# Encoder with gated linear attention, grouped-query attention and convolutional feed-forward layers

A Trainium2 kernel in Tile, and a series of changes to it. Each change is traced through the code, then its result is given.

The kernel runs a bidirectional gated linear attention layer, a feed-forward block, an eight-head softmax attention layer and a second feed-forward block over 512 tokens, with the residual kept in the eight `x` tiles of pool `cp`. Most products split each F32 operand into an F32R high part and an F32R low part, and `mm3` accumulates three TensorE matmuls per product in one of eight PSUM banks. Most weights arrive by DMA in tiles of tag "raw", and `Weights` splits them into tags "wh" and "wl" just ahead of use. In `attention`, a loop over 32 blocks runs `scores` and `shares` for block t, `turn` for block t - 4 and `mix` for block t - 6 when it is odd-numbered, with pieces of other generators placed between them by `plan`. Slots of each tag, and the semaphores that order the engines, follow from the recorded accesses to each tile.

## The inputs

The reference program's inputs, by name, type and shape:

~~~text
x: float32 [1, 512, 1024]
norm_mix: float32 [2, 1024]
norm_ffn: float32 [2, 1024]
gla_w_in: float32 [1, 1024, 3104]
gla_w_gate_up_f: float32 [1, 16, 512]
gla_b_gate_f: float32 [1, 512]
gla_w_gate_up_b: float32 [1, 16, 512]
gla_b_gate_b: float32 [1, 512]
gla_norm: float32 [1, 256]
gla_w_out: float32 [1, 1024, 1024]
attn_w_qkv: float32 [1, 1024, 1536]
attn_q_norm: float32 [1, 128]
attn_k_norm: float32 [1, 128]
attn_w_out: float32 [1, 1024, 1024]
ffn_w_up: float32 [2, 1024, 5632]
ffn_w_conv: float32 [2, 3, 5632]
ffn_b_conv: float32 [2, 5632]
ffn_w_down: float32 [2, 2816, 1024]
~~~

## The kernel

This version passes the check below.

~~~python
import collections
from contextlib import ExitStack
import concourse.bass as bass
from concourse import mybir
from concourse._compat import with_exitstack
from concourse.masks import make_identity, make_lower_triangular
F32 = mybir.dt.float32
F32R = mybir.dt.float32r
U8 = mybir.dt.uint8
AF = mybir.ActivationFunctionType
ALU = mybir.AluOpType
P = 128
S = 512
D = 1024
KC = D // P
NT = S // P
EPS = 1e-6
GH, DK, DV = 4, 128, 256
CHUNK = 64
QH, HD = 8, 128
DFF = 2816
FC = DFF // P
SEG_BANKS = (("acc", "acc", "pt", "pt"), ("s", "s", "acc", "acc"), ("acc", "pt", "pt", "s"), ("s", "acc", "acc", "acc"))
GATE_STEPS, GATE_LAG = (0, 2, 5, 7, 10, 12, 15, 17), 2
LAGS = (4, 6)
Q_STEPS = {1: (0, (4,) * 4), 2: (4, (3, 3, 2, 2, 2, 2, 2)), 3: (11, (2,) * 8)}
Q_READY = {1: (4, (3, 3, 2, 1, 1, 0, 1)), 2: (11, (3, 2, 2, 1, 1, 1, 0, 1)), 3: (19, (3, 2, 2, 1, 1, 1, 0, 1))}
O_STEPS = (22, 23, 25, 27, 29, 31, 32, 33, 34, 35, 36, 37)
PC_NORM = 0
PC_BG = PC_NORM + 32
PC_QK = PC_BG + 8
PC_N = PC_QK + 4
@with_exitstack
def hybrid_encoder_kernel(
    ctx: ExitStack,
    tc,
    xT: bass.AP,
    par: bass.AP,
    conv: bass.AP,
    gla_norm: bass.AP,
    w_gate: bass.AP,
    rope: bass.AP,
    scan_mask: bass.AP,
    w_vg: bass.AP,
    w_r: bass.AP,
    w_kq: bass.AP,
    w_gout: bass.AP,
    w_akq: bass.AP,
    w_av: bass.AP,
    w_aout: bass.AP,
    w_up: bass.AP,
    w_down: bass.AP,
    out: bass.AP,
):
    nc = tc.nc
    pe, act, dve, pool, sync = nc.tensor, nc.scalar, nc.vector, nc.gpsimd, nc.sync
    mm = pe.matmul
    cp = ctx.enter_context(tc.tile_pool(name="cp", bufs=1))
    sp = ctx.enter_context(tc.tile_pool(name="sp", bufs=1))
    pp = ctx.enter_context(tc.tile_pool(name="pp", bufs=1, space=bass.MemoryType.PSUM))
    uid = [0]
    def nm(s):
        uid[0] += 1
        return f"{s}{uid[0]}"
    PS = {"acc": 3, "s": 2, "pt": 2, "po": 1}
    def bank(tag, n):
        return pp.tile([P, S], F32, tag=tag, bufs=PS[tag], name=nm(n))
    def pair(tag, bufs, dt, n):
        return sp.tile([P, 2 * S], dt, tag=tag, bufs=bufs, name=nm(n))
    def big(dt, n):
        return pair("g", 22, dt, n)
    def tmp(tag, n, w=S):
        return sp.tile([P, w], F32, tag=tag, bufs={"u": 4, "t": 6, "sq": 3}[tag], name=nm(n))
    def tiny(w, n, tag="tiny"):
        return sp.tile([P, 8], F32, tag=tag, bufs={"tiny": 36, "tiny2": 4}[tag], name=nm(n))[:, :w]
    x = [cp.tile([P, S], F32, name=f"x{c}") for c in range(KC)]
    prm = cp.tile([P, PC_N], F32, name="prm")
    class Weights:
        def __init__(self):
            self.todo, self.made, self.raw, self.by_dma, self.pending = [], {}, {}, [], []
        def add(self, src):
            for i in range(src.shape[0]):
                self.todo += [(src, i, 0), (src, i, 1)]
        def make(self, key):
            src, i, h = key
            if h == 0 and (id(src), i) not in self.raw:
                t = sp.tile([P, 4 * S], F32, tag="raw", bufs=2, name=nm("raw"))
                sync.dma_start(t, src[i])
                self.raw[id(src), i] = t
            r = self.raw[id(src), i][:, h * 2 * S : (h + 1) * 2 * S]
            hi, lo = pair("wh", 3, F32R, "wh"), pair("wl", 3, F32R, "wl")
            if any(src is a and i < n for a, n in self.by_dma):
                act.activation(hi, r, AF.Copy)
                act.activation(lo, r, AF.Copy, scale=-1.0)
                self.pending.append((lo, r))
            else:
                self.split(hi, lo, r, 2 if src is w_vg and i < 2 else 1, src is w_vg and i == 0 and h == 0)
            self.made[id(src), i, h] = (hi, lo)
        def flush(self):
            for lo, r in self.pending:
                pool.dma_start(lo.bitcast(F32), r, accum_op=ALU.add)
            self.pending = []
        def split(self, hi, lo, r, pieces, first):
            n = 2 * S // pieces
            for q in range(pieces):
                sl = slice(q * n, (q + 1) * n)
                if first and q == 0:
                    dve.tensor_copy(hi[:, sl], r[:, sl])
                else:
                    act.activation(hi[:, sl], r[:, sl], AF.Copy)
                dve.tensor_tensor(lo[:, sl], r[:, sl], hi[:, sl].bitcast(F32), ALU.subtract)
        def half(self, src, n):
            key = (id(src), n // 2, n % 2)
            self.flush()
            while key not in self.made:
                self.make(self.todo.pop(0))
            if self.todo:
                self.make(self.todo.pop(0))
            return self.made.pop(key)
    W = Weights()
    up = [w_up[i] for i in range(2)]
    down = [w_down[i] for i in range(2)]
    for a in (w_vg, w_kq, w_gout, up[0], down[0]):
        W.add(a)
    qk_order = [w_akq[i : i + 1] for i in range(w_akq.shape[0])]
    for a in qk_order[:2] + [w_av] + qk_order[2:] + [w_aout, up[1], down[1]]:
        W.add(a)
    W.by_dma += [(a, 1) for a in qk_order + [w_av]] + [(w_aout, 2)]
    act.dma_start(prm, par)
    raw = [sp.tile([P, 4 * S], F32, tag="raw", bufs=2, name=f"first{i}") for i in range(2)]
    for c in range(KC):
        sync.dma_start(x[c], xT[c * P : (c + 1) * P, :])
        r = slice((c % 4) * S, (c % 4 + 1) * S)
        sync.dma_start(raw[c // 4][:, r], w_vg[c // 4, :, r])
        W.raw[id(w_vg), c // 4] = raw[c // 4]
    ident = cp.tile([P, P], F32, name="ident")
    make_identity(nc, ident)
    two = tmp("u", "two")
    dve.memset(two[:, :P], 2.0 ** -5)
    dve.memset(two[:, P : 2 * P], -(2.0 ** -5))
    warm = bank("po", "warm")
    for i in range(7):
        mm(warm[:, :P], two[:, :P], two[:, P : 2 * P], start=i in (0, 3), stop=i in (2, 6))
    halfneg = cp.tile([P, 8], F32, name="halfneg")
    dve.tensor_copy(halfneg, warm[:, :8])
    ones = cp.tile([P, 1], F32, name="ones")
    dve.memset(ones, 1.0 / D)
    bd = cp.tile([P, 2], F32, name="bd")
    dve.memset(bd, 0.0)
    dve.memset(bd[0:64, 0:1], 1.0 / HD)
    dve.memset(bd[64:128, 1:2], 1.0 / HD)
    def rsqrt_eps(src, w, n, scale=None, tag="tiny"):
        t = tiny(w, n, tag)
        if scale is None:
            dve.tensor_scalar(t, src, EPS, None, ALU.add)
        else:
            dve.tensor_scalar(t, src, scale, EPS, ALU.mult, ALU.add)
        r = tiny(w, n, tag)
        pool.tensor_tensor(r, t, halfneg[:, :w], ALU.pow)
        return r
    def bcast_rows(cols):
        ps = bank("po", "bc")
        for j in range(NT):
            pe.transpose(ps[:, j * P : (j + 1) * P], cols[j], ident)
        return ps
    class Norm:
        def __init__(self, idx):
            self.idx = idx
            self.ss = None
            self.hl = [None] * KC
            self.done = 0
        def chunk(self, c, late=False):
            self.high(c)
            self.low(c)
            if not late:
                self.square(c)
        def weight(self, c):
            return prm[:, PC_NORM + self.idx * KC + c : PC_NORM + self.idx * KC + c + 1]
        def high(self, c):
            t = pair("xhl", 8, F32R, "xhl")
            act.activation(t[:, :S], x[c], AF.Copy, scale=self.weight(c))
            self.hl[c] = (t[:, :S], t[:, S:])
        def low(self, c):
            hi, lo = self.hl[c]
            dve.scalar_tensor_tensor(lo, x[c], self.weight(c), hi.bitcast(F32), ALU.mult, ALU.subtract)
        def square(self, c):
            q = tmp("sq", "sq")
            act.activation(q, x[c], AF.Square)
            if self.ss is None:
                self.ss = q
            else:
                dve.tensor_tensor(self.ss, self.ss, q, ALU.add)
            self.done += 1
        def tokens(self):
            assert self.done == KC
            ps = bank("po", "ms")
            for j in range(NT):
                mm(ps[:, j : j + 1], self.ss[:, j * P : (j + 1) * P], ones, start=True, stop=True)
            self.ms = ps[:, :NT]
            r = rsqrt_eps(self.ms, NT, "rtok")
            self.rtok = cp.tile([P, NT], F32, name=nm("rtok"))
            dve.tensor_copy(self.rtok, r)
        def rows(self):
            b = bcast_rows([self.rtok[:, j : j + 1].to_broadcast([P, P]) for j in range(NT)])
            self.R = sp.tile([P, S], F32, tag="R", bufs=1, name=nm("R"))
            dve.tensor_copy(self.R, b)
    def mm3(ps, wh, wl, mh, ml, start, stop):
        mm(ps, wh, mh, start=start, stop=False)
        mm(ps, wh, ml, start=False, stop=False)
        mm(ps, wl, mh, start=False, stop=stop)
    def feature_steps(wh, wl, hl, ps):
        for k in range(KC):
            sl = slice(k * P, (k + 1) * P)
            mm3(ps, wh[:, sl], wl[:, sl], *hl[k], k == 0, k == KC - 1)
            if k == 2:
                W.flush()
            yield
    def feature_tile(*a):
        for _ in feature_steps(*a):
            pass
    def token_steps(src, i0, hl, ps, width, per_half):
        for hf in range(KC // per_half):
            wh, wl = W.half(src, i0 + hf)
            for kk in range(per_half):
                k = hf * per_half + kk
                sl = slice(kk * width, (kk + 1) * width)
                js = [slice(j * P, (j + 1) * P) for j in range(NT)]
                todo = [(j, i) for j in range(NT) for i in range(3)]
                if src is w_vg and i0 + k < 2:
                    todo.sort(key=lambda a: a[1])
                for j, i in todo:
                    mm(ps[j][:, :width], hl[k][i == 2][:, js[j]], (wl if i == 1 else wh)[:, sl],
                       start=k == 0 and i == 0, stop=k == KC - 1 and i == 2)
                if kk == 1:
                    W.flush()
                yield
    def token_tiles(*a):
        for _ in token_steps(*a):
            pass
    def out_steps(src, hl, nxt):
        pss, ws = {}, {}
        def part(ng, ks):
            if ng not in pss:
                pss[ng] = [bank("s" if ng % 2 else "acc", "op") for _ in range(2)]
            for k in ks:
                hf, kk = divmod(k, 4)
                if (ng, hf) not in ws:
                    ws[ng, hf] = W.half(src, ng * 2 + hf)
                wh, wl = ws[ng, hf]
                for i, (wt, mv) in enumerate(((wh, hl[k][0]), (wh, hl[k][1]), (wl, hl[k][0]))):
                    for n in range(2):
                        sl = slice((kk * 2 + n) * P, (kk * 2 + n + 1) * P)
                        mm(pss[ng][n], wt[:, sl], mv, start=k == 0 and i == 0, stop=k == KC - 1 and i == 2)
                W.flush()
                yield
        def end(ng):
            for n in range(2):
                c = ng * 2 + n
                dve.tensor_tensor(x[c], x[c], pss[ng][n], ALU.add)
                nxt.chunk(c)
        yield from part(0, range(6))
        yield from part(1, range(6))
        for ng in range(2):
            yield from part(ng, (6, 7))
            end(ng)
        for ng in (2, 3):
            yield from part(ng, range(KC))
            end(ng)
    def gla(norm, nxt):
        norm.high(0)
        W.make(W.todo.pop(0))
        norm.low(0)
        for c in range(1, KC):
            norm.chunk(c, late=True)
        gc = big(F32, "gconst")
        mfull = gc[:, 0 : S + 1]
        gnw = gc[:, 640 : 640 + DV]
        v = [big(F32, "v") for _ in range(NT)]
        g = [big(F32, "g") for _ in range(NT)]
        def seg(i, between=None):
            ps = [bank(tag, "vg") for tag in SEG_BANKS[i]]
            for n, _ in enumerate(token_steps(w_vg, i * 4, norm.hl, ps, S, 2)):
                if between is not None:
                    between(n)
            return ps
        def seg_out(ps, dst, h):
            for j in range(NT):
                o = dst[j][:, h * S : (h + 1) * S]
                r = norm.rtok[:, j : j + 1]
                dve.tensor_scalar(o, ps[j], r, None, ALU.mult)
        ps = seg(0)
        for c in range(KC):
            norm.square(c)
        norm.tokens()
        seg_out(ps, v, 0)
        sync.dma_start(mfull, scan_mask)
        sync.dma_start(gnw, gla_norm)
        smask = cp.tile([P, P], U8, name="smask")
        tri = gc[:, 896 : 896 + P]
        make_lower_triangular(nc, tri, val=1.0, diag=False)
        dve.tensor_copy(smask, tri)
        cw = cp.tile([P, 2 * 2 * FC * 4], F32, name="cw")
        rraw = sp.tile([P, KC * 32], F32, tag="sq", bufs=3, name="rraw")
        sync.dma_start(rraw, w_r)
        rw = pair("wh", 3, F32R, "rw")
        rv = rraw.rearrange("p (k o c) -> p k o c", k=KC, o=1)
        rw4 = rw.rearrange("p (k o c) -> p k o c", k=KC, o=4)
        act.activation(rw4[:, :, 0:3, :], rv.to_broadcast([P, KC, 3, 32]), AF.Copy)
        dve.tensor_tensor(rw4[:, :, 3:4, :], rv, rw4[:, :, 0:1, :].bitcast(F32), ALU.subtract)
        graw = sp.tile([P, 4 * S], F32, tag="raw", bufs=2, name="graw")
        for i in range(4):
            sync.dma_start(graw[i * 32 : (i + 1) * 32, : 2 * S], w_gate)
        gst = big(F32R, "gst")
        act.activation(gst, graw[:, : 2 * S], AF.Copy)
        pool.tensor_tensor(gst[64:96, :], graw[64:96, : 2 * S], gst[64:96, :].bitcast(F32), ALU.subtract)
        rp = bank("acc", "rp")
        for k in range(KC):
            for i in range(2):
                mm(rp, rw[:, k * P : (k + 1) * P], norm.hl[k][i], start=k == 0 and i == 0, stop=k == KC - 1 and i == 1)
        norm.rows()
        rf = tmp("u", "rf")
        dve.tensor_tensor(rf, rp, norm.R, ALU.mult)
        rst = sp.tile([P, S], F32R, tag="u", bufs=4, name="rst")
        act.activation(rst, rf, AF.Copy)
        dve.tensor_tensor(rst[32:64, :], rf[32:64, :], rst[32:64, :].bitcast(F32), ALU.subtract)
        EK, FK = {}, {}
        act.preload_act_table_set("natural_log_exp_and_others")
        def gate(n):
            h, d = divmod(n, 2)
            z = bank("po", "z")
            col = (d * GH + h) * P
            mm(z, gst[:, col : col + P], rst, start=True, stop=True)
            b = prm[:, PC_BG + d * GH + h : PC_BG + d * GH + h + 1]
            a = tmp("u", "ga")
            act.activation(a, z, AF.Abs, bias=b)
            m = tmp("u", "gm")
            dve.tensor_scalar(m, z, b, 0.0, ALU.add, ALU.min)
            act.activation(a, a, AF.Exp, scale=-1.0)
            act.activation(a, a, AF.Ln, bias=1.0)
            pool.tensor_tensor(m, m, a, ALU.subtract)
            yield
            a3 = a.rearrange("p (s t) -> p s t", t=P)
            fk, t1 = tiny(4, "fk"), tiny(4, "t1")
            if d == 0:
                dve.tensor_tensor_scan(a, mfull[:, 0:S], m, 0.0, ALU.mult, ALU.add)
                first, second, halves = a[:, 63::P], a[:, 127::P], a3[:, :, :CHUNK]
                here, there = slice(0, 3), slice(1, 4)
            else:
                dve.tensor_tensor_scan(a[:, ::-1], mfull[:, 1 : S + 1][:, ::-1], m[:, ::-1], 0.0,
                                       ALU.mult, ALU.add)
                first, second, halves = a[:, 64::P], a[:, 0::P], a3[:, :, CHUNK:]
                here, there = slice(1, 4), slice(0, 3)
            dve.tensor_copy(t1, first)
            dve.tensor_tensor(fk[:, here], second[:, here], t1[:, there], ALU.add)
            dve.tensor_tensor(halves, halves, t1.rearrange("p (s o) -> p s o", o=1).to_broadcast([P, NT, CHUNK]),
                              ALU.subtract)
            e = big(F32, "ek")
            act.activation(e[:, :S], a, AF.Exp, scale=1.0 / 16)
            act.activation(e[:, S:], a, AF.Exp, scale=-1.0 / 16)
            act.activation(fk[:, here], fk[:, here], AF.Exp, scale=1.0 / 16)
            EK[h, d], FK[h, d] = e, fk
        gates = [gate(n) for n in range(2 * GH)]
        def beside(n):
            for lag in (GATE_LAG, 0):
                if n - lag in GATE_STEPS:
                    next(gates[GATE_STEPS.index(n - lag)], None)
        seg_out(seg(1, beside), v, 1)
        seg_out(seg(2, lambda n: beside(KC + n)), g, 0)
        seg_out(seg(3, lambda n: beside(2 * KC + n)), g, 1)
        oh = [None] * KC
        def proj(h):
            kqt = big(F32, "kq")
            tag = "acc" if h else "pt"
            psk = bank(tag, "k")
            feature_tile(*W.half(w_kq, 2 * h), norm.hl, psk)
            dve.tensor_tensor(kqt[:, S:], psk, norm.R, ALU.mult)
            psq = bank(tag, "q")
            feature_tile(*W.half(w_kq, 2 * h + 1), norm.hl, psq)
            dve.scalar_tensor_tensor(kqt[:, :S], psq, DK ** -0.5, norm.R, ALU.mult, ALU.mult)
            return kqt
        def core(h, kqt, then):
            ends = big(F32, "end")
            ends = [ends[:, :S], ends[:, S:]]
            for d in range(2):
                e, f = EK[h, d], ends[d]
                dve.tensor_tensor(e[:, S:], e[:, S:], kqt[:, S:], ALU.mult)
                dve.tensor_tensor(e[:, :S], e[:, :S], kqt[:, :S], ALU.mult)
                sup = slice(0, 3) if d == 0 else slice(1, 4)
                v3 = lambda t: t.rearrange("p (s t) -> p s t", t=P)[:, sup, :]
                pool.tensor_tensor(v3(f), v3(e[:, S:]), FK[h, d][:, sup].rearrange("p (s o) -> p s o", o=1)
                                   .to_broadcast([P, 3, P]), ALU.mult)
            orders, keys = ([0, 1, 2], [3, 2, 1]), []
            for d, order in enumerate(orders):
                kt = bank("pt", "kt")
                for i, s in enumerate(order):
                    pe.transpose(kt[:, i * P : (i + 1) * P], ends[d][:, s * P : (s + 1) * P], ident)
                kts = tmp("t", "kts")
                act.activation(kts[:, : 3 * P], kt[:, : 3 * P], AF.Copy)
                keys.append(kts)
            at = tmp("t", "at")
            banks = []
            for d in range(2):
                e = EK[h, d]
                b = bank("acc" if h == GH - 1 else "s", "in")
                for s in range(NT):
                    o = s * P
                    mm(b[:, o : o + P], e[:, S + o : S + o + P], e[:, o : o + P], start=True, stop=True)
                banks.append(b)
            act.activation(at, banks[0], AF.Copy)
            def upper():
                dve.copy_predicated(at3, msk, banks[1].rearrange("p (s c) -> p s c", c=P))
            at3 = at.rearrange("p (s c) -> p s c", c=P)
            msk = smask.rearrange("p (o c) -> p o c", o=1).to_broadcast([P, NT, P])
            st = {}
            hs = slice(h * DV, (h + 1) * DV)
            for d, order in enumerate(orders):
                kts = keys[d]
                sa = tmp("t", "sa")
                sb = tmp("t", "sb") if d == 0 else st["b"]
                st["b"] = sb
                step = 1 if d == 0 else -1
                kv = bank("acc", "kv")
                kv2 = bank("po", "kv2")
                place = [kv[:, :DV], kv[:, DV:], kv2[:, :DV]]
                slot = [sa[:, :DV], sa[:, DV:], sb[:, d * DV : (d + 1) * DV]]
                for i, s in enumerate(order):
                    mm(place[i], kts[:, i * P : (i + 1) * P], v[s][:, hs], start=True, stop=True)
                act.activation(slot[0], place[0], AF.Copy)
                for i in (1, 2):
                    last = dve.scalar_tensor_tensor(slot[i], slot[i - 1], FK[h, d][:, order[i] : order[i] + 1],
                                                    place[i], ALU.mult, ALU.add)
                for i, s in enumerate(order):
                    st[d, s + step] = slot[i]
                if d == 0:
                    with tc.issue_after(last.ins) if h == GH - 1 else ExitStack():
                        upper()
            if then is not None:
                then()
            oss = tiny(4, "oss")
            og = []
            for s in range(NT):
                if s % 2 == 0:
                    bo = bank("s", "o")
                po = bo[:, (s % 2) * DV : (s % 2 + 1) * DV]
                parts = [(at[:, s * P : (s + 1) * P], v[s][:, hs])]
                for d in range(2):
                    if (d, s) in st:
                        parts.append((EK[h, d][:, s * P : (s + 1) * P], st[d, s]))
                for i, (l, r) in enumerate(parts):
                    mm(po, l, r, start=i == 0, stop=i == len(parts) - 1)
                og.append(po)
            for s in range(NT):
                junk = tmp("sq", "junk", DV)
                act.activation(junk, og[s], AF.Square, accum_out=oss[:, s : s + 1])
            ors = rsqrt_eps(oss, NT, "ors", 1.0 / DV)
            for s in range(NT):
                dve.scalar_tensor_tensor(g[s][:, hs], og[s], ors[:, s : s + 1], g[s][:, hs], ALU.mult, ALU.mult)
        def tail(h):
            for c in (2 * h, 2 * h + 1):
                tp = bank("pt", "tp")
                for s in range(NT):
                    pe.transpose(tp[:, s * P : (s + 1) * P], g[s][:, c * P : (c + 1) * P], ident)
                t = pair("xhl", 8, F32R, "oT")
                act.activation(t[:, :S], tp, AF.Copy)
                dve.tensor_tensor(t[:, S:], tp, t[:, :S].bitcast(F32), ALU.subtract)
                oh[c] = (t[:, :S], t[:, S:])
        kqt = proj(0)
        for j in range(NT):
            act.activation(g[j], g[j], AF.Silu)
            pool.tensor_tensor(g[j].rearrange("p (h c) -> p h c", c=DV), g[j].rearrange("p (h c) -> p h c", c=DV),
                               gnw.rearrange("p (o c) -> p o c", o=1).to_broadcast([P, GH, DV]), ALU.mult)
        for h in range(GH):
            nxtk = proj(h + 1) if h + 1 < GH else None
            core(h, kqt, (lambda: tail(h - 1)) if h else None)
            kqt = nxtk
        sync.dma_start(cw, conv)
        osteps = out_steps(w_gout, oh, nxt)
        for _ in range(12):
            next(osteps)
        tail(GH - 1)
        for _ in osteps:
            pass
        return cw
    def ffn(layer, norm, cw, nxt):
        hl = []
        for m in range(FC):
            res, pss = [], []
            for t in range(2):
                ps = bank("s" if t else "acc", "up")
                feature_tile(*W.half(up[layer], 2 * m + t), norm.hl, ps)
                pss.append(ps)
                if m == 0 and t == 0:
                    norm.tokens()
                elif m == 0:
                    norm.rows()
            for t in range(2):
                ps = pss[t]
                cc = ((layer * 2 + t) * FC + m) * 4
                w = lambda i: cw[:, cc + i : cc + i + 1]
                u = tmp("u", "u")
                dve.tensor_tensor(u, ps, norm.R, ALU.mult)
                y = tmp("t", "y")
                act.activation(y, u, AF.Identity, scale=w(1), bias=w(3))
                dve.scalar_tensor_tensor(y[:, 1:], u[:, : S - 1], w(0), y[:, 1:], ALU.mult, ALU.add)
                dve.scalar_tensor_tensor(y[:, : S - 1], u[:, 1:], w(2), y[:, : S - 1], ALU.mult, ALU.add)
                res.append(y)
            act.activation(res[1], res[1], AF.Silu)
            dve.tensor_tensor(res[0], res[0], res[1], ALU.mult)
            t = big(F32R, "gu")
            act.activation(t[:, :S], res[0], AF.Copy)
            dve.tensor_tensor(t[:, S:], res[0], t[:, :S].bitcast(F32), ALU.subtract)
            hl.append((t[:, :S], t[:, S:]))
        cur, last = None, []
        for c in range(KC):
            ps = bank("acc", "dn")
            for k in range(FC):
                u = c * FC + k
                if u % 8 == 0:
                    cur = W.half(down[layer], u // 8)
                sl = slice((u % 8) * P, (u % 8 + 1) * P)
                if nxt is None and c == KC - 1 and k >= FC - 2:
                    last.append((cur[0][:, sl], cur[1][:, sl], *hl[k]))
                    continue
                mm3(ps, cur[0][:, sl], cur[1][:, sl], *hl[k], k == 0, k == FC - 1)
            for cols in (slice(0, S // 2), slice(S // 2, S)):
                for i, (wh, wl, mh, ml) in enumerate(last):
                    mm3(ps[:, cols], wh, wl, mh[:, cols], ml[:, cols], False, cols.stop == S and i == len(last) - 1)
            if nxt is not None or c < KC - 1:
                dve.tensor_tensor(x[c], x[c], ps, ALU.add)
                if nxt is not None:
                    nxt.chunk(c)
                else:
                    sync.dma_start(out[c * P : (c + 1) * P, :], x[c])
            else:
                for sl, queue in ((slice(0, S // 2), sync), (slice(S // 2, S), act)):
                    dve.tensor_tensor(x[c][:, sl], x[c][:, sl], ps[:, sl], ALU.add)
                    queue.dma_start(out[c * P : (c + 1) * P, sl], x[c][:, sl])
    def attention(norm, nxt):
        act.preload_act_table_set("natural_log_exp_and_others")
        cs = big(F32, "rope")
        sync.dma_start(cs, rope)
        cos, sin = cs[:, :S], cs[:, S:]
        eps = cp.tile([P, 2 * NT], F32, name="eps")
        eps = {1.0: eps[:, :NT], float(HD): eps[:, NT:]}
        by_block = lambda a: a.rearrange("p (j o) -> p j o", o=1).to_broadcast([P, NT, 2])
        by_two = lambda a: a.rearrange("p (j e) -> p j e", e=2)
        def scale_tok(sq, by, keep):
            ps = bank("pt", "hs")
            for j in range(NT):
                mm(ps[:, 2 * j : 2 * j + 2], sq[:, j * P : (j + 1) * P], bd, start=True, stop=True)
            t = tiny(8, "hs", "tiny2")
            dve.scalar_tensor_tensor(by_two(t), by_two(ps[:, :8]), by, by_block(eps[by]), ALU.mult, ALU.add)
            o = cp.tile([P, 8], F32, name=nm(keep))
            pool.tensor_tensor(o, t, halfneg, ALU.pow)
            return o
        def roped(i, wcol, by, keep, tag="acc"):
            pa, pb = bank(tag, "A"), bank(tag, "B")
            yield from feature_steps(*W.half(qk_order[i], 0), norm.hl, pa)
            yield from feature_steps(*W.half(qk_order[i], 1), norm.hl, pb)
            qa, qb = tmp("sq", "qa"), tmp("sq", "qb")
            act.activation(qa, pa, AF.Square)
            act.activation(qb, pb, AF.Square)
            dve.tensor_tensor(qa, qa, qb, ALU.add)
            yield
            wa, wb = prm[:, wcol : wcol + 1], prm[:, wcol + 1 : wcol + 2]
            t = [tmp("u", "rt") for _ in range(4)]
            rt = ((t[0], pa, wa, cos), (t[2], pa, wa, sin), (t[1], pb, wb, sin), (t[3], pb, wb, cos))
            def turned(n):
                dst, src, w, tab = rt[n]
                dve.scalar_tensor_tensor(dst, src, w, tab, ALU.mult, ALU.mult)
            turned(0)
            yield
            sc = scale_tok(qa, by, keep)
            yield
            turned(1)
            yield
            turned(2)
            yield
            yield
            turned(3)
            yield
            res = big(F32, "ry")
            res = [res[:, :S], res[:, S:]]
            sub = dve if tag == "s" or keep == "ksc" else pool
            def head(e):
                r = slice(64 * e, 64 * e + 64)
                sub.tensor_tensor(res[e][0:64, :], t[0][r, :], t[1][r, :], ALU.subtract)
                pool.tensor_tensor(res[e][64:128, :], t[2][r, :], t[3][r, :], ALU.add)
                return res[e]
            return head, sc
        def split(y, tile_):
            act.activation(tile_[:, :S], y, AF.Copy)
            dve.tensor_tensor(tile_[:, S:], y, tile_[:, :S].bitcast(F32), ALU.subtract)
        def whole(gen):
            while True:
                try:
                    next(gen)
                except StopIteration as e:
                    return e.value
        def kpair():
            head, ksc = yield from roped(0, PC_QK + 2, 1.0, "ksc")
            ky, kk = [head(0)], []
            yield
            ky.append(head(1))
            for e in range(2):
                yield
                ps = bcast_rows([ksc[:, 2 * j + e : 2 * j + e + 1].to_broadcast([P, P]) for j in range(NT)])
                dve.tensor_tensor(ky[e], ky[e], ps, ALU.mult)
                t = big(F32R, "k")
                split(ky[e], t)
                kk.append(t)
            return kk
        heads = {}
        def qpair(i, tag="acc"):
            head, sc = yield from roped(1 + i, PC_QK, float(HD), "qsc", tag)
            for e in range(2):
                y = head(e)
                yield
                t = big(F32R, "q")
                split(y, t)
                heads[2 * i + e] = (t, sc, e)
                yield
        def run(gen, n):
            for _ in range(n):
                next(gen)
        kg, qg = kpair(), qpair(0, "s")
        run(kg, 16)
        norm.tokens()
        for n, e in eps.items():
            dve.tensor_scalar(e, norm.ms, EPS, EPS * n, ALU.add, ALU.mult)
        run(qg, 4)
        run(kg, 2)
        run(qg, 2)
        run(kg, 7)
        run(qg, 8)
        kk = whole(kg)
        run(qg, 2)
        ps = [bank("acc" if j < 2 else "pt", "av") for j in range(NT)]
        vg2 = token_steps(w_av, 0, norm.hl, ps, 2 * HD, 4)
        run(qg, 2)
        run(vg2, 1)
        run(qg, 6)
        run(vg2, 3)
        whole(qg)
        whole(vg2)
        vh, vl = big(F32R, "vh"), big(F32R, "vl")
        for j in range(NT):
            sl = slice(j * 256, (j + 1) * 256)
            act.activation(vh[:, sl], ps[j][:, :256], AF.Copy, scale=norm.rtok[:, j : j + 1])
            dve.scalar_tensor_tensor(vl[:, sl], ps[j][:, :256], norm.rtok[:, j : j + 1], vh[:, sl].bitcast(F32),
                                     ALU.mult, ALU.subtract)
        oh = [None] * QH
        probs, pts, pos = {}, {}, {}
        def scores(h, j):
            qt, sc, e = heads[h]
            kt = kk[h // 4]
            js = slice(j * P, (j + 1) * P)
            s = bank("s", "s")
            mm3(s, qt[:, js], qt[:, S + j * P : S + (j + 1) * P], kt[:, :S], kt[:, S:], True, True)
            scj = sc[:, 2 * j + e : 2 * j + e + 1]
            mx, nb, sm, rc = (tiny(1, n) for n in ("mx", "nb", "sm", "rc"))
            dve.reduce_max(mx, s, axis=mybir.AxisListType.X)
            dve.tensor_scalar(nb, mx, scj, -1.0, ALU.mult, ALU.mult)
            p = tmp("t", "p")
            act.activation(p, s, AF.Exp, scale=scj, bias=nb, accum_out=sm)
            probs[h, j] = (p, sm, rc)
        def shares(h, j):
            p, sm, rc = probs[h, j]
            dve.reciprocal(rc, sm)
            dve.tensor_scalar(p, p, rc, None, ALU.mult)
            probs[h, j] = p
        def turn(h, j):
            hf, i = divmod(j, 2)
            if i == 0:
                pts[h, hf] = tuple(big(F32R, n).rearrange("p (k q) -> p k q", q=256) for n in ("pth", "ptl"))
            ph3, pl3 = pts[h, hf]
            p = probs.pop((h, j))
            tp = bank("pt", "pt")
            for k in range(NT):
                pe.transpose(tp[:, k * P : (k + 1) * P], p[:, k * P : (k + 1) * P], ident)
            isl = slice(i * P, (i + 1) * P)
            tp3 = tp.rearrange("p (k q) -> p k q", q=P)
            act.activation(ph3[:, :, isl], tp3, AF.Copy)
            dve.tensor_tensor(pl3[:, :, isl], tp3, ph3[:, :, isl].bitcast(F32), ALU.subtract)
        def mix(h, hf):
            ph3, pl3 = pts.pop((h, hf))
            vo = (h // 4) * HD
            if hf == 0:
                pos[h] = bank("po", "po")
            dst = pos[h][:, hf * 256 : (hf + 1) * 256]
            for k in range(NT):
                vsl = slice(k * 256 + vo, k * 256 + vo + HD)
                mm3(dst, vh[:, vsl], vl[:, vsl], ph3[:, k, :], pl3[:, k, :], k == 0, k == NT - 1)
            if hf == 1:
                t = big(F32R, "oT") if h < 4 else pair("xhl", 8, F32R, "oT")
                split(pos[h], t)
                oh[h] = (t[:, :S], t[:, S:])
        LAG, LAG2 = LAGS
        blocks = [(h, j) for h in range(QH) for j in range(NT)]
        osteps = out_steps(w_aout, oh, nxt)
        plan = collections.defaultdict(list)
        for i in range(1, QH // 2):
            g = qpair(i)
            for first, counts in (Q_STEPS[i], Q_READY[i]):
                for t, n in enumerate(counts):
                    plan[first + t] += [g] * n
        for t in O_STEPS:
            plan[t].append(osteps)
        for t in range(len(blocks) + LAG2):
            if t < len(blocks):
                scores(*blocks[t])
            for g in plan[t]:
                next(g, None)
            if LAG <= t < len(blocks) + LAG:
                turn(*blocks[t - LAG])
            if t < len(blocks):
                shares(*blocks[t])
            if t >= LAG2:
                h, j = blocks[t - LAG2]
                if j % 2 == 1:
                    mix(h, j // 2)
        whole(osteps)
    norms = [Norm(i) for i in range(4)]
    cw = gla(norms[0], norms[1])
    ffn(0, norms[1], cw, norms[2])
    attention(norms[2], norms[3])
    ffn(1, norms[3], cw, None)
def _layout(inputs):
    import numpy as np
    i = {k: np.asarray(v) for k, v in inputs.items()}
    con = np.ascontiguousarray
    a = {}
    a["xT"] = con(i["x"][0].T)
    fm = lambda w: w.reshape(-1, P).T
    q, k = i["attn_q_norm"][0], i["attn_k_norm"][0]
    dup = lambda w: np.concatenate([w, w])[:, None]
    a["par"] = con(np.concatenate(
        [fm(i["norm_mix"][0]), fm(i["norm_ffn"][0]), fm(i["norm_mix"][1]), fm(i["norm_ffn"][1]),
         fm(i["gla_b_gate_f"][0]), fm(i["gla_b_gate_b"][0]),
         dup(q[:64]), dup(q[64:]), dup(k[:64]), dup(k[64:])], axis=1))
    cv = np.concatenate([i["ffn_w_conv"], i["ffn_b_conv"][:, None, :]], axis=1)
    a["conv"] = con(cv.reshape(2, 4, 2 * FC, P).transpose(3, 0, 2, 1).reshape(P, -1))
    a["gla_norm"] = con(np.broadcast_to(i["gla_norm"][0], (P, DV)))
    wg = np.zeros((32, 1024), np.float32)
    wg[:16, :512] = i["gla_w_gate_up_f"][0]
    wg[16:, 512:] = i["gla_w_gate_up_b"][0]
    a["w_gate"] = wg
    inv = (10000.0 ** (-np.arange(32) / 32)).astype(np.float32)
    row = np.repeat(np.arange(8, dtype=np.float32), 64)
    col = np.tile(np.arange(64, dtype=np.float32), 8)
    ang = np.concatenate([row[:, None] * inv, col[:, None] * inv], axis=1).T.astype(np.float64)
    ang = np.concatenate([ang, ang])
    a["rope"] = con(np.concatenate([np.cos(ang), np.sin(ang)], axis=1).astype(np.float32))
    sm = np.ones((P, S + 1), np.float32)
    sm[:, ::CHUNK] = 0.0
    a["scan_mask"] = sm
    w = i["gla_w_in"][0]
    ks = lambda m: m.reshape(m.shape[0] // P, P, -1)
    vg = ks(w[:, 1024:3072]).reshape(2, 4, P, 4, S)
    a["w_vg"] = con(vg.transpose(3, 0, 2, 1, 4).reshape(8, P, 4 * S))
    a["w_r"] = con(ks(w[:, 3072:]).transpose(1, 0, 2).reshape(P, KC * 32))
    qk = ks(w[:, :1024]).reshape(KC, P, 2, GH, P)[:, :, ::-1]
    a["w_kq"] = con(qk.transpose(3, 1, 2, 0, 4).reshape(GH, P, 4 * S))
    def outw(m):
        return con(ks(m).reshape(KC, P, 4, 2, P).transpose(2, 1, 0, 3, 4).reshape(4, P, 4 * S))
    a["w_gout"] = outw(i["gla_w_out"][0])
    w = i["attn_w_qkv"][0]
    def halves(m):
        n = m.shape[1] // 256
        t = m.reshape(KC, P, n, 2, 2, 64)
        return t.transpose(2, 1, 4, 0, 3, 5).reshape(n, P, 4 * S)
    a["w_akq"] = con(np.concatenate([halves(w[:, 1024:1280]), halves(w[:, :1024])]))
    a["w_av"] = con(ks(w[:, 1280:]).transpose(1, 0, 2).reshape(1, P, 4 * S))
    a["w_aout"] = outw(i["attn_w_out"][0])
    up = i["ffn_w_up"].reshape(2, KC, P, 2, FC, P)
    a["w_up"] = con(up.transpose(0, 4, 2, 3, 1, 5).reshape(2, FC, P, 4 * S))
    dn = i["ffn_w_down"].reshape(2, FC, P, KC, P)
    dn = dn.transpose(0, 3, 1, 2, 4).reshape(2, KC * FC // 16, 16, P, P)
    a["w_down"] = con(dn.transpose(0, 1, 3, 2, 4).reshape(2, -1, P, 4 * S))
    return a
def kernel(**inputs):
    import numpy as _np
    import concourse.bacc as _bacc
    import concourse.tile as _tile
    from concourse import mybir as _mybir
    from concourse.bass_utils import run_bass_kernel_spmd as _run
    nc = _bacc.Bacc("TRN2", target_bir_lowering=False, num_devices=1)
    arrays, args = {}, {}
    for name, a in _layout(inputs).items():
        arrays[f"in_{name}_dram"] = a
        args[name] = nc.dram_tensor(f"in_{name}_dram", a.shape, _mybir.dt.from_np(a.dtype), kind="ExternalInput").ap()
    args["out"] = nc.dram_tensor("out_0_dram", (D, S), _mybir.dt.from_np(_np.dtype("float32")), kind="ExternalOutput").ap()
    with _tile.TileContext(nc) as tc:
        hybrid_encoder_kernel(tc, **args)
    r = _run(nc, [arrays], core_ids=[0])
    return _np.ascontiguousarray(r.results[0]["out_0_dram"].T)[None]
~~~

## The check

Each version is built for the chip and then run in the instruction-level simulator with its race detector on. The run must end, and the outputs must be finite and agree with the reference within bounds. A version can fail by a data race (a PSUM bank conflict among them), a semaphore race, a deadlock, NaN or inf, wrong values, a read of memory that it has not written, or a refusal by the build. The simulator fills memory that was never written with NaN and refuses most reads of bytes that still belong to an earlier tile. Tile gives a tile its slot at its first write; tiles of one tag take their slots in the order in which the code first writes them, while other ready work may be reordered; a deadlock over slots is found when the kernel is built.

## Change 1, to the kernel above

~~~diff
--- before.py
+++ after.py
@@ -133,14 +133,17 @@
         r = slice((c % 4) * S, (c % 4 + 1) * S)
         sync.dma_start(raw[c // 4][:, r], w_vg[c // 4, :, r])
         W.raw[id(w_vg), c // 4] = raw[c // 4]
-    ident = cp.tile([P, P], F32, name="ident")
-    make_identity(nc, ident)
+    eye = tmp("sq", "eye")[:, :P]
+    make_identity(nc, eye)
+    identr = cp.tile([P, P], F32R, name="ident")
+    dve.tensor_copy(identr, eye)
+    ident = identr.bitcast(F32)
     two = tmp("u", "two")
     dve.memset(two[:, :P], 2.0 ** -5)
-    dve.memset(two[:, P : 2 * P], -(2.0 ** -5))
+    dve.memset(two[:, P : 2 * P], -(2.0 ** -6))
     warm = bank("po", "warm")
-    for i in range(7):
-        mm(warm[:, :P], two[:, :P], two[:, P : 2 * P], start=i in (0, 3), stop=i in (2, 6))
+    for i in range(8):
+        mm(warm[:, :P], two[:, :P], two[:, P : 2 * P], start=i == 0, stop=i == 7)
     halfneg = cp.tile([P, 8], F32, name="halfneg")
     dve.tensor_copy(halfneg, warm[:, :8])
     ones = cp.tile([P, 1], F32, name="ones")
@@ -669,6 +672,10 @@
             dve.reciprocal(rc, sm)
             dve.tensor_scalar(p, p, rc, None, ALU.mult)
             probs[h, j] = p
+        def copy(h, j):
+            t = sp.tile([P, S], F32R, tag="t", bufs=6, name=nm("pr"))
+            act.dma_start(t.bitcast(F32), probs[h, j])
+            probs[h, j] = t
         def turn(h, j):
             hf, i = divmod(j, 2)
             if i == 0:
@@ -709,6 +716,8 @@
         for t in range(len(blocks) + LAG2):
             if t < len(blocks):
                 scores(*blocks[t])
+            if 1 <= t <= len(blocks):
+                copy(*blocks[t - 1])
             for g in plan[t]:
                 next(g, None)
             if LAG <= t < len(blocks) + LAG:
~~~

The change builds the identity as F32R with an F32 view `ident`, reworks the `warm` matmuls behind `halfneg`, and copies each probability tile by DMA into an F32R tile. Two things are to be checked: whether `pe.transpose` in `turn` accepts an F32R input beside F32 `ident` and F32 `tp`, and whether the eight accumulating matmuls leave exactly -0.5 in `halfneg`.

`copy(*blocks[t - 1])` runs at steps 1 to 32 and ends with `probs[h, j] = t`, where `t` is declared F32R. Only the DMA destination is seen as F32, through `t.bitcast(F32)`; the stored tile keeps its type. At step 4 `turn` pops block 0, which was copied at step 1, so `p` is F32R.

`pe.transpose(tp[:, k * P : (k + 1) * P], p[:, k * P : (k + 1) * P], ident)` is a matmul with `p` stationary and `ident` moving, and `ident = identr.bitcast(F32)` is F32. Once one input of a matmul is F32 or F32R, the other must have the same type, and these two count as different. The pair is refused at k = 0. The transposes built earlier read F32 `ends[d]`, `g[s]` and broadcast columns, which match `ident`.

In `warm`, each matmul adds 128 · 2^-5 · (-2^-6) = -1/16. `start=i == 0` opens one group, and eight terms give exactly -0.5. That place holds; the build stops at the transpose.

Verdict: the build refuses it.

Result: the version was refused by the build.

~~~text
AssertionError: matmul: lhsT has dtype dt.float32r and rhs dt.float32; when either input is float32 or float32r both must have the same dtype (the compiler back end fails NEFF generation with NCC_IBIR034 "Mixing of 32-bit and non-32-bit Matmult inputs not supported"); tensor_copy one operand into a tile of the other's dtype
  line 803, in kernel: hybrid_encoder_kernel(tc, **args)
  line 735, in hybrid_encoder_kernel: attention(norms[2], norms[3])
  line 724, in attention: turn(*blocks[t - LAG])
  line 687, in turn: pe.transpose(tp[:, k * P : (k + 1) * P], p[:, k * P : (k + 1) * P], ident)
~~~

## Change 2, to the kernel above

~~~diff
--- before.py
+++ after.py
@@ -133,8 +133,11 @@
         r = slice((c % 4) * S, (c % 4 + 1) * S)
         sync.dma_start(raw[c // 4][:, r], w_vg[c // 4, :, r])
         W.raw[id(w_vg), c // 4] = raw[c // 4]
-    ident = cp.tile([P, P], F32, name="ident")
-    make_identity(nc, ident)
+    itmp = tmp("sq", "itmp")
+    make_identity(nc, itmp[:, :P])
+    identr = cp.tile([P, P], F32R, name="identr")
+    dve.tensor_copy(identr, itmp[:, :P])
+    ident = identr.bitcast(F32)
     two = tmp("u", "two")
     dve.memset(two[:, :P], 2.0 ** -5)
     dve.memset(two[:, P : 2 * P], -(2.0 ** -5))
@@ -668,7 +671,9 @@
             p, sm, rc = probs[h, j]
             dve.reciprocal(rc, sm)
             dve.tensor_scalar(p, p, rc, None, ALU.mult)
-            probs[h, j] = p
+            pr = sp.tile([P, S], F32R, tag="t", bufs=6, name=nm("pr"))
+            sync.dma_start(pr.bitcast(F32), p)
+            probs[h, j] = pr
         def turn(h, j):
             hf, i = divmod(j, 2)
             if i == 0:
@@ -677,7 +682,7 @@
             p = probs.pop((h, j))
             tp = bank("pt", "pt")
             for k in range(NT):
-                pe.transpose(tp[:, k * P : (k + 1) * P], p[:, k * P : (k + 1) * P], ident)
+                pe.transpose(tp[:, k * P : (k + 1) * P].bitcast(F32R), p[:, k * P : (k + 1) * P], identr)
             isl = slice(i * P, (i + 1) * P)
             tp3 = tp.rearrange("p (k q) -> p k q", q=P)
             act.activation(ph3[:, :, isl], tp3, AF.Copy)
~~~

The change stores the identity as F32R, copies probabilities by DMA in `shares` into an F32R tile `pr`, and makes `turn` transpose in F32R. Two things are to be checked: whether the F32R transpose has matching operand types and delivers the values the split into `ph3` and `pl3` needs, and whether six slots of tag "t" hold every live `p` and `pr` without deadlock.

`pr` and `identr` are both declared F32R, and the output is `tp[:, k * P : (k + 1) * P].bitcast(F32R)`. `sync.dma_start(pr.bitcast(F32), p)` has F32 at both ends, so it copies words without a cast; `flush` likewise writes through `lo.bitcast(F32)` by DMA. `dve.tensor_copy` writes `identr` as F32R, where 0 and 1 are exact. The Trainium skill, page "PSUM — Partial Sum Buffer", states that a transpose writes its input type uncast. So `tp` holds 4-byte words that `tp3` reads as F32; `ph3` takes the rounded value and `pl3` the difference. The types match and the values arrive.

Step t writes `p` of block t in `scores`, frees `pr` of block t - 4 in `turn`, then writes `pr` of block t in `shares`. At the first write, `pr` of blocks t - 4 to t - 1 hold four slots. At the second, three `pr` and `p` hold four. All other tiles of the tag that are first written before these have their last access earlier in the code. Five of six slots suffice, so no write waits on a later instruction.

Verdict: it passes the check.

Result: the version passed the check.

## Change 3, to the kernel above

~~~diff
--- before.py
+++ after.py
@@ -133,14 +133,17 @@
         r = slice((c % 4) * S, (c % 4 + 1) * S)
         sync.dma_start(raw[c // 4][:, r], w_vg[c // 4, :, r])
         W.raw[id(w_vg), c // 4] = raw[c // 4]
-    ident = cp.tile([P, P], F32, name="ident")
-    make_identity(nc, ident)
+    eye = tmp("sq", "eye")[:, :P]
+    make_identity(nc, eye)
+    identr = cp.tile([P, P], F32R, name="ident")
+    dve.tensor_copy(identr, eye)
+    ident = identr.bitcast(F32)
     two = tmp("u", "two")
     dve.memset(two[:, :P], 2.0 ** -5)
-    dve.memset(two[:, P : 2 * P], -(2.0 ** -5))
+    dve.memset(two[:, P : 2 * P], -(2.0 ** -6))
     warm = bank("po", "warm")
-    for i in range(7):
-        mm(warm[:, :P], two[:, :P], two[:, P : 2 * P], start=i in (0, 3), stop=i in (2, 6))
+    for i in range(8):
+        mm(warm[:, :P], two[:, :P], two[:, P : 2 * P], start=i == 0, stop=i == 7)
     halfneg = cp.tile([P, 8], F32, name="halfneg")
     dve.tensor_copy(halfneg, warm[:, :8])
     ones = cp.tile([P, 1], F32, name="ones")
@@ -669,6 +672,10 @@
             dve.reciprocal(rc, sm)
             dve.tensor_scalar(p, p, rc, None, ALU.mult)
             probs[h, j] = p
+        def copy(h, j):
+            t = sp.tile([P, S], F32R, tag="t", bufs=6, name=nm("pr"))
+            act.dma_start(t.bitcast(F32), probs[h, j])
+            probs[h, j] = t
         def turn(h, j):
             hf, i = divmod(j, 2)
             if i == 0:
@@ -677,7 +684,7 @@
             p = probs.pop((h, j))
             tp = bank("pt", "pt")
             for k in range(NT):
-                pe.transpose(tp[:, k * P : (k + 1) * P], p[:, k * P : (k + 1) * P], ident)
+                pe.transpose(tp[:, k * P : (k + 1) * P].bitcast(F32R), p[:, k * P : (k + 1) * P], identr)
             isl = slice(i * P, (i + 1) * P)
             tp3 = tp.rearrange("p (k q) -> p k q", q=P)
             act.activation(ph3[:, :, isl], tp3, AF.Copy)
@@ -709,6 +716,8 @@
         for t in range(len(blocks) + LAG2):
             if t < len(blocks):
                 scores(*blocks[t])
+            if 1 <= t <= len(blocks):
+                copy(*blocks[t - 1])
             for g in plan[t]:
                 next(g, None)
             if LAG <= t < len(blocks) + LAG:
~~~

The change makes the identity F32R, reworks the matmuls behind `halfneg`, copies probabilities by DMA one step later, and transposes them in F32R. Two things are to be checked: whether `p` and `pr` tiles of tag "t" fit six slots with `copy` a step after `shares`, and whether the F32R transpose in `turn` accepts `pr`, filled through `bitcast(F32)`, and returns its values.

In step t the code runs `scores` of block t, `copy(*blocks[t - 1])`, `turn` of block t - 4 and `shares` of block t. When `p` of t is first written, `pr` of t - 4, t - 3 and t - 2 and `p` of t - 1 hold four slots. When `pr` of t - 1 is first written, these and `p` of t hold five, and it takes the sixth. `p` of t - 2 and `pr` of t - 5 were released by the DMA and the transposes of step t - 1, earlier in the code. The copy then frees `p` of t - 1 and `turn` frees `pr` of t - 4, so the next step again starts with four. No circle forms.

The Trainium skill, page "DMA: Bandwidth & Descriptors", says an F32R destination always casts and casts belong to GpSimd. `t.bitcast(F32)` leaves F32 at both ends, so the ACT queue copies plain words. The stored tile, `identr` and the output view are F32R. A transpose writes its input type uncast, and `tp3` reads those words as F32. The values return intact.

Verdict: it passes the check.

Result: the version passed the check.

## Change 4, to the kernel above

~~~diff
--- before.py
+++ after.py
@@ -668,7 +668,9 @@
             p, sm, rc = probs[h, j]
             dve.reciprocal(rc, sm)
             dve.tensor_scalar(p, p, rc, None, ALU.mult)
-            probs[h, j] = p
+            pr = sp.tile([P, S], F32R, tag="t", bufs=6, name=nm("pr"))
+            sync.dma_start(pr.bitcast(F32), p)
+            probs[h, j] = pr
         def turn(h, j):
             hf, i = divmod(j, 2)
             if i == 0:
~~~

The change makes `shares` copy each probability tile by DMA into a new F32R tile `pr`, which `turn` then transposes in place of `p`. Two things are to be checked: whether `pe.transpose` in `turn` accepts F32R `pr` together with F32 `ident` and F32 `tp`, and whether six slots of tag "t" hold every live `p` and `pr` without deadlock.

`shares` now ends with `probs[h, j] = pr`, and `pr` is declared F32R. The view `pr.bitcast(F32)` serves the DMA destination alone; what `probs` keeps is the F32R tile. `ident = cp.tile([P, P], F32, name="ident")` is F32, and so is `tp`, from `bank`. With `LAG` = 4, `turn` first runs at step 4 on block 0 and pops its `pr`.

`pe.transpose(tp[:, k * P : (k + 1) * P], p[:, k * P : (k + 1) * P], ident)` is a matmul of the stationary `p` with the moving `ident`. If either matmul input is F32 or F32R, both must have one type, and equal width does not make F32R and F32 the same. The instruction is refused at k = 0 while the kernel is being traced.

The slots are no obstacle. At the write of `p` for block t, `pr` of t - 4 to t - 1 hold four slots. At the write of `pr`, three earlier `pr` and `p` hold four. Five of the six are enough; the operand types alone stop the version.

Verdict: the build refuses it.

Result: the version was refused by the build.

~~~text
AssertionError: matmul: lhsT has dtype dt.float32r and rhs dt.float32; when either input is float32 or float32r both must have the same dtype (the compiler back end fails NEFF generation with NCC_IBIR034 "Mixing of 32-bit and non-32-bit Matmult inputs not supported"); tensor_copy one operand into a tile of the other's dtype
  line 796, in kernel: hybrid_encoder_kernel(tc, **args)
  line 728, in hybrid_encoder_kernel: attention(norms[2], norms[3])
  line 717, in attention: turn(*blocks[t - LAG])
  line 682, in turn: pe.transpose(tp[:, k * P : (k + 1) * P], p[:, k * P : (k + 1) * P], ident)
~~~

## Change 5, on top of change 2

~~~diff
--- before.py
+++ after.py
@@ -671,9 +671,7 @@
             p, sm, rc = probs[h, j]
             dve.reciprocal(rc, sm)
             dve.tensor_scalar(p, p, rc, None, ALU.mult)
-            pr = sp.tile([P, S], F32R, tag="t", bufs=6, name=nm("pr"))
-            sync.dma_start(pr.bitcast(F32), p)
-            probs[h, j] = pr
+            probs[h, j] = p
         def turn(h, j):
             hf, i = divmod(j, 2)
             if i == 0:
@@ -682,7 +680,7 @@
             p = probs.pop((h, j))
             tp = bank("pt", "pt")
             for k in range(NT):
-                pe.transpose(tp[:, k * P : (k + 1) * P].bitcast(F32R), p[:, k * P : (k + 1) * P], identr)
+                pe.transpose(tp[:, k * P : (k + 1) * P], p[:, k * P : (k + 1) * P], ident)
             isl = slice(i * P, (i + 1) * P)
             tp3 = tp.rearrange("p (k q) -> p k q", q=P)
             act.activation(ph3[:, :, isl], tp3, AF.Copy)
~~~

The change removes the DMA copy into `pr` and returns the transposes of `turn` to F32, with `ident` remaining an F32 view of `identr`. Two things are to be checked: whether `ident`, a bitcast of an F32R tile, serves as an exact F32 identity in every transpose, and whether each `p` keeps its slot of tag "t" from `scores` until `turn` has read it.

`make_identity(nc, itmp[:, :P])` writes an F32 tile of tag "sq", and `dve.tensor_copy(identr, itmp[:, :P])` copies it into the F32R tile. Its values are 0.0 and 1.0, with no low significand bits to lose, so rounding to F32R leaves each word unchanged. `ident = identr.bitcast(F32)` then reads those words as an F32 identity. The transposes pair it with F32 inputs: the broadcast columns in `bcast_rows`, `ends[d]`, `g[s]`, and `p` in `turn`, which comes from `tmp` and is F32 again. Each transpose reads the tile that the copy wrote, so a recorded dependency orders it. The identity is exact and the types match.

`scores` first writes `p` by the `AF.Exp` activation, `shares` scales it in place, and `turn` reads it four steps later. In step t `scores` stands before `turn`, so at the write for block t the tiles of t - 4 to t - 1 hold four slots and the new one takes a fifth of six. A slot is released only after every access to its tile, the four transposes included. Each `p` therefore keeps its slot until it is read.

Verdict: it passes the check.

Result: the version passed the check.

## Change 6, on top of change 3

~~~diff
--- before.py
+++ after.py
@@ -684,7 +684,7 @@
             p = probs.pop((h, j))
             tp = bank("pt", "pt")
             for k in range(NT):
-                pe.transpose(tp[:, k * P : (k + 1) * P].bitcast(F32R), p[:, k * P : (k + 1) * P], identr)
+                pe.transpose(tp[:, k * P : (k + 1) * P], p[:, k * P : (k + 1) * P], ident)
             isl = slice(i * P, (i + 1) * P)
             tp3 = tp.rearrange("p (k q) -> p k q", q=P)
             act.activation(ph3[:, :, isl], tp3, AF.Copy)
@@ -716,8 +716,6 @@
         for t in range(len(blocks) + LAG2):
             if t < len(blocks):
                 scores(*blocks[t])
-            if 1 <= t <= len(blocks):
-                copy(*blocks[t - 1])
             for g in plan[t]:
                 next(g, None)
             if LAG <= t < len(blocks) + LAG:
~~~

The change stops calling `copy` and transposes F32 `p` with `ident` again, keeping the F32R identity tile and the eight-matmul `warm` sequence. Two things are to be checked: whether `ident`, the F32 view of `identr`, is an exact identity of the type its transposes need, and whether the single accumulation group in `warm` gives `halfneg` exactly -0.5.

`dve.tensor_copy(identr, eye)` rounds the F32 identity in `eye` to F32R. The words are 0.0 and 1.0, which this rounding leaves as they are, and `ident = identr.bitcast(F32)` reads them back as F32. With `copy` uncalled, `probs[h, j] = p` in `shares` keeps the F32 tile from `tmp`. `turn` thus pairs F32 `p` with F32 `ident` and F32 `tp`; `ends[d]`, `g[s]` and the columns of `bcast_rows` are F32 too. The identity is exact and each pair has one type.

In `warm`, `two[:, :P]` holds 2^-5 and `two[:, P : 2 * P]` holds -(2^-6). Each matmul sums 128 products of -2^-11, which is -2^-4. `start=i == 0` clears the written bits of the bank, so the first matmul overwrites and the next seven add. The partial sums are multiples of 1/16 down to -8/16, all exact in F32. `dve.tensor_copy(halfneg, warm[:, :8])` reads the bank after all eight, through the dependency on `warm`. `halfneg` is exactly -0.5, the exponent that `ALU.pow` needs.

Verdict: it passes the check.

Result: the version passed the check.

## Change 7, to the kernel above

~~~diff
--- before.py
+++ after.py
@@ -669,6 +669,10 @@
             dve.reciprocal(rc, sm)
             dve.tensor_scalar(p, p, rc, None, ALU.mult)
             probs[h, j] = p
+        def copy(h, j):
+            t = sp.tile([P, S], F32R, tag="t", bufs=6, name=nm("pr"))
+            act.dma_start(t.bitcast(F32), probs[h, j])
+            probs[h, j] = t
         def turn(h, j):
             hf, i = divmod(j, 2)
             if i == 0:
@@ -709,6 +713,8 @@
         for t in range(len(blocks) + LAG2):
             if t < len(blocks):
                 scores(*blocks[t])
+            if 1 <= t <= len(blocks):
+                copy(*blocks[t - 1])
             for g in plan[t]:
                 next(g, None)
             if LAG <= t < len(blocks) + LAG:
~~~

The change adds a function `copy` that, one step after `shares`, moves each probability tile by DMA into an F32R tile, which `turn` then transposes. Two things are to be checked: whether six slots of tag "t" hold every live `p` and `pr` until `turn` frees them, and whether `pe.transpose` accepts an F32R input with F32 `ident` and F32 `tp`.

In step t, `scores` first writes `p` of block t, `copy(*blocks[t - 1])` writes the F32R tile of t - 1, and `turn` frees the F32R tile of t - 4. At the write in `copy`, the F32R tiles of t - 4, t - 3 and t - 2, `p` of t - 1 and `p` of t hold five slots, and the new tile takes the sixth. The tiles before them were released by the copy and the transposes of step t - 1, so no first write waits on a later instruction. The slots hold.

`copy` ends with `probs[h, j] = t`, and `t` is declared F32R; `t.bitcast(F32)` is only the DMA's view of it. At step 4 `turn` pops block 0 and calls `pe.transpose(tp[:, k * P : (k + 1) * P], p[:, k * P : (k + 1) * P], ident)`. That is a matmul of the F32R stationary `p` with `ident`, made by `cp.tile([P, P], F32, name="ident")`. When one matmul input is F32 or F32R, the other must have the same type. F32R against F32 does not, so the build refuses the transpose at k = 0.

Verdict: the build refuses it.

Result: the version was refused by the build.

~~~text
AssertionError: matmul: lhsT has dtype dt.float32r and rhs dt.float32; when either input is float32 or float32r both must have the same dtype (the compiler back end fails NEFF generation with NCC_IBIR034 "Mixing of 32-bit and non-32-bit Matmult inputs not supported"); tensor_copy one operand into a tile of the other's dtype
  line 800, in kernel: hybrid_encoder_kernel(tc, **args)
  line 732, in hybrid_encoder_kernel: attention(norms[2], norms[3])
  line 721, in attention: turn(*blocks[t - LAG])
  line 684, in turn: pe.transpose(tp[:, k * P : (k + 1) * P], p[:, k * P : (k + 1) * P], ident)
~~~
